# A change to a kernel

A Trainium2 kernel in raw Bass. Each change is traced through the code before it is run; then its result is given, and at the end why.

## The inputs

From the reference program:

~~~python
D_MODEL = 1024
BATCH = 1
SEQ = 256
DEPTH = 2
GRID_W = 64
CTX_LEN = 256
EPS = 1e-6
N_MOD = 6
SSD_EXPAND = 2
D_INNER = SSD_EXPAND * D_MODEL
SSD_HEAD_DIM = 64
SSD_HEADS = D_INNER // SSD_HEAD_DIM
SSD_GROUPS = 8
D_STATE = 128
CONV_K = 5
CHUNK = 128
GN = SSD_GROUPS * D_STATE
CONV_CH = D_INNER + 2 * GN
SSD_IN = D_INNER + CONV_CH + 2 * SSD_HEADS
Q_HEADS = 16
KV_HEADS = 4
Q_PER_KV = Q_HEADS // KV_HEADS
HEAD_DIM = 64
Q_W = Q_HEADS * HEAD_DIM
KV_W = KV_HEADS * HEAD_DIM
WINDOW = 128
BLOCK = 128
ROPE_BASE = 10000.0
AXIS_DIM = HEAD_DIM // 2
ROPE_FREQS = AXIS_DIM // 2
D_FF = 2816
N_EXPERTS = 8
TOP_K = 2
D_FF_EXPERT = 3584
N_SSD = (DEPTH + 1) // 2
N_ATTN = DEPTH // 2
N_DENSE = (DEPTH + 1) // 2
N_MOE = DEPTH // 2
kernel_name = 'hybrid_ssd_swa_moe_dit_block'
F32 = jnp.float32
~~~

The reference program's inputs, by name, type and shape:

~~~text
x: float32 [1, 256, 1024]
c: float32 [1, 1024]
ctx: float32 [1, 256, 1024]
c_ctx: float32 [1024]
w_mod: float32 [2, 1024, 6144]
b_mod: float32 [2, 6144]
norm1_w: float32 [2, 1024]
norm2_w: float32 [2, 1024]
ssd_w_in: float32 [1, 1024, 6208]
ssd_conv_w: float32 [1, 5, 4096]
ssd_conv_b: float32 [1, 4096]
ssd_dt_bias: float32 [1, 2, 32]
ssd_a_log: float32 [1, 2, 32]
ssd_d: float32 [1, 2, 32]
ssd_norm_w: float32 [1, 2048]
ssd_w_out: float32 [1, 2048, 1024]
attn_w_qkv: float32 [1, 1024, 1536]
attn_b_qkv: float32 [1, 1536]
attn_sink: float32 [1, 16]
attn_w_o: float32 [1, 1024, 1024]
attn_b_o: float32 [1, 1024]
ffn_w1: float32 [1, 1024, 2816]
ffn_w3: float32 [1, 1024, 2816]
ffn_w2: float32 [1, 2816, 1024]
moe_router: float32 [1, 1024, 8]
moe_w1: float32 [1, 8, 1024, 3584]
moe_w3: float32 [1, 8, 1024, 3584]
moe_w2: float32 [1, 8, 3584, 1024]
final_norm_w: float32 [1024]
~~~

## The kernel

This version passes the check below. Parts that the changes do not touch are left out, as marked.

~~~python
from contextlib import ExitStack
import numpy as np
import concourse.bass as bass
from concourse import mybir
F32 = mybir.dt.float32
F32R = mybir.dt.float32r
I32 = mybir.dt.int32
U32 = mybir.dt.uint32
ALU = mybir.AluOpType
ACT = mybir.ActivationFunctionType
AX = mybir.AxisListType
P = 128
# ... lines 13 to 34 left out
UNIT = 2048
RAW = 11
# ... lines 37 to 44 left out
def down_units(s):
    return part_width(s) // 256
def expert_stream():
    order = []
    for e in range(E_N):
        order += [("up", e, 0, i) for i in range(up_units(0))]
        if e:
            order += [("down", e - 1, PARTS - 1, i) for i in range(down_units(PARTS - 1))]
        for s in range(1, PARTS):
            order += [("up", e, s, i) for i in range(up_units(s))]
            order += [("down", e, s - 1, i) for i in range(down_units(s - 1))]
    return order + [("down", E_N - 1, PARTS - 1, i) for i in range(down_units(PARTS - 1))]
# ... lines 57 to 67 left out
    order += [("wout", j, h) for j, h in ((1, 0), (0, 1), (1, 1), (2, 0), (2, 1), (3, 0), (3, 1))]
    for b in range(FF_BLOCKS):
        order += [("w1", b, 0), ("mod", 2 * b, 0), ("w3", b, 0), ("mod", 2 * b + 1, 0)]
    order += [("w2", 0, 0), ("mod", 22, 0), ("w2", 0, 1), ("mod", 23, 0), ("w2", 0, 2)]
    order += [("w2", j, h) for j in range(1, 4) for h in range(3)]
    order += [("q", 0, 0), ("q", 1, 0), ("k", 0, 0), ("q", 2, 0), ("q", 3, 0), ("v", 0, 0)]
    return order + [("wo", j, 0) for j in range(4)]
DENSE = dense_stream()
D_AT = {x: n for n, x in enumerate(DENSE)}
SPLITS = [x for x in DENSE if x[0] not in ("mod", "m0")]
SP_AT = {x: n for n, x in enumerate(SPLITS)}
D_RAW = 4
D_HIGH = 2
W0 = 3 * GROUPS
W2_K = ((0, 8), (8, 8), (16, 6))
EARLY = ("x", 0, 0)
MOD_PAIRS = [(p, 4 + p) for p in range(4)] + [(2 * p, 2 * p + 1) for p in range(4, 12)]
def dense_places():
    slot, before, arrived = [], [], []
    last, total, ring = [None] * (D_RAW + 1), [0] * (D_RAW + 1), 0
    for n, unit in enumerate(DENSE):
        u = D_RAW
# ... lines 90 to 96 stand in the diff
        last[u] = n
    return slot, before, arrived
D_SLOT, D_BEFORE, D_ARRIVED = dense_places()
def dense_width(unit):
    return 256 * (W2_K[unit[2]][1] if unit[0] == "w2" else KT)
STREAM = expert_stream()
AT = {x: n for n, x in enumerate(STREAM)}
N_UNITS = len(STREAM)
V_BMOD = 0
V_N1 = 96
V_N2 = 112
V_CB = 128
V_SN = 160
V_BO = 176
V_FIN = 184
V_C = 192
V_CC = 200
V_BQ = 208
V_BK = 216
V_CW = 224
V_SKIP = 384
# ... lines 118 to 130 left out
def shape_constants():
# ... lines 132 to 145 left out
    pos = np.stack([t // 64, t % 64]).astype(np.float32)
    ang = pos[(i % 64) // 32] * inv[i % 16][:, None]
# ... lines 148 to 182 left out
def pack_dense(i):
    out = np.zeros((len(DENSE), P, UNIT), np.float32)
# ... lines 185 to 187 left out
    for n, (kind, j, h) in enumerate(DENSE):
# ... lines 189 to 203 left out
def pack_experts(i):
    out = np.empty((N_UNITS, P, UNIT), np.float32)
    w1, w3, w2 = i["moe_w1"][0], i["moe_w3"][0], i["moe_w2"][0]
    for n, (kind, e, s, j) in enumerate(STREAM):
        if kind == "down":
# ... lines 209 to 219 left out
def backbone(nc, xt_in, vecs, wdt_in, bv_in, fw_in, dense, experts_w, consts, out):
    es = ExitStack()
    with es:
# ... lines 223 to 259 left out
        flag = sb("flag", 8, I32)
# ... lines 261 to 299 left out
        d_raw = [at(f"d_raw{i}", b, UNIT) for i, b in enumerate(d_raw_at)]
# ... lines 301 to 349 left out
        w_raw = [at(f"w_raw{i}", b, UNIT) for i, b in enumerate(raw_at)]
# ... lines 351 to 357 left out
        macc = xT[:, :, 0:256]
# ... lines 359 to 371 left out
        oh1 = a4.take(16).rearrange("p (a e) -> p a e", a=2)
        oh2 = a4.take(16).rearrange("p (a e) -> p a e", a=2)
        comb = a4.take(16).rearrange("p (a e) -> p a e", a=2)
        pos = a4.take(16).rearrange("p (a e) -> p a e", a=2)
        pos2 = a4.take(16).rearrange("p (a e) -> p a e", a=2)
        gts = a4.take(16)
# ... lines 378 to 381 left out
        ps = [es.enter_context(nc.psum_tensor(f"ps{i}", [P, 512], F32)) for i in range(8)]
# ... lines 383 to 396 left out
        S = {}
        for n in """consts_in vecs_in x_in0 x_in1 x_in2 x_in3 wdt_in bv_in tri_in rowb_in reload_in spill_out
# ... lines 399 to 404 left out
            d_in0 d_in1 d_in2 d_in3 d_in4 d_used dhi_done dlo_done ghi_done glo_done hidhi_done hidlo_done
            q_pre q_rot q_t1 qkv_free q_out v_out
            mask_r negs_op s_ps s_mx s_nm s_sk s_ske s_exp s_den s_rd s_pt s_ptc s_pv s_bc o_cp o_fp o_hi o_out at_y
            lg_ps rt_op rt_act rk_ps h2_ps h2_sb flag_done
            g_op ga_ps xhi_done xlo_done gx_ps pg_done msil_done gh_done mt_ps hhi_done hlo_done
            sc_ps macc_op whi_done wlo_done w_used
            unit_in0 unit_in1 unit_in2 unit_in3 unit_in4 unit_in5 unit_in6 unit_in7 unit_in8 unit_in9 unit_in10
            yhi_done ylo_done fw_in xt_ps fin_y fin_v fin_rms fin_o out_done""".split():
            S[n] = sem(n)
        unit_in = [S[f"unit_in{i}"] for i in range(RAW)]
        x_in = [S[f"x_in{i}"] for i in range(4)]
        d_in = [S[f"d_in{i}"] for i in range(D_RAW + 1)]
        block = es.enter_context(nc.Block())
        @block.sync
        def _(sp):
            sp.dma_start(col[:], vecs).then_inc(S["vecs_in"], 16)
            sp.dma_start(cst[:, 0:256], consts[:, 0:256]).then_inc(S["consts_in"], 16)
            sp.dma_start(cst[:, C_IOTA:C_N], consts[:, C_IOTA:C_N]).then_inc(S["band_in"], 16)
            for j in range(4):
                sp.dma_start(xT[:, 2 * j:2 * j + 2, :], xt_in[:, 1024 * j:1024 * j + 1024]
                             .rearrange("p (k t) -> p k t", k=2)).then_inc(x_in[j], 16)
# ... lines 426 to 435 stand in the diff
                else:
                    sp.wait_ge(S["y_ready"], 2 * g)
                for d in range(2):
                    src = scr[d * HEADS + g * HPG:d * HEADS + g * HPG + HPG, :]
                    sp.dma_start(rowb[d], src.unsqueeze(0).to_broadcast([P, HPG, NTOK])).then_inc(S["rowb_in"], 16)
            def keep_group(g):
                sp.wait_ge(S["gT_done"], 2 * g + 2)
                a = gate_slot(2 * g)
                sp.dma_start(kept[:, 1024 * (g - 2):1024 * (g - 1)], gbuf[:, a:a + 2, :].rearrange("p k t -> p (k t)"))\
                    .then_inc(S["spill_out"], 16)
            for n in range(4):
                load_dense(n)
            load_dense(D_AT[EARLY])
            sp.dma_start(wdt, wdt_in).then_inc(S["wdt_in"], 16)
            sp.dma_start(cst[:, 256:C_BAND], consts[:, 256:C_BAND]).then_inc(S["tri_in"], 16)
            for n, unit in enumerate(DENSE):
                if n < 4 or unit == EARLY:
                    continue
                if unit[0] == "m0" and 8 <= unit[1] < 23 and unit[1] % 2:
                    load_rowb((unit[1] - 9) // 2)
                if unit == ("wout", 1, 0):
                    load_rowb(7)
                    sp.wait_ge(S["d_used"], D_AT[("z", 7, 0)] + 1)
                    sp.wait_ge(S["spill_out"], 64)
                    for j in range(2):
                        sp.dma_start(hT[:, 4 * j:4 * j + 4, :], kept[:, 2048 * j:2048 * j + 2048]
                                     .rearrange("p (k t) -> p k t", k=4)).then_inc(S["reload_in"], 16)
                if unit == ("q", 0, 0):
                    sp.wait_ge(S["mod_done"], 36)
                    sp.dma_start(cst[:, C_BAND:C_IOTA], consts[:, C_BAND:C_IOTA]).then_inc(S["band_in"], 16)
                if unit == ("wo", 1, 0):
                    sp.dma_start(vb, bv_in).then_inc(S["bv_in"], 16)
                load_dense(n)
                if unit[0] == "z" and 4 <= unit[1]:
                    keep_group(unit[1] - 2)
            def experts(ps_):
                for i in range(N_UNITS):
                    n = N_UNITS * ps_ + i
                    if n == 5:
                        sp.wait_ge(S["d_used"], len(DENSE))
                    if n == RAW:
                        sp.wait_ge(S["lg_ps"], 1)
                        for h in range(2):
                            sp.dma_start(fw[h][:, 0:512], fw_in[:, 512 * h:512 * h + 512]).then_inc(S["fw_in"], 16)
# ... lines 480 to 488 stand in the diff
            with sp.If(over > 0):
                experts(1)
            for tt in range(2):
                sp.wait_ge(S["fin_o"], 2 * tt + 2)
                sp.dma_start(out[0, tt * P:tt * P + P, :], otm[:, tt, :]).then_inc(S["out_done"], 16)
            sp.wait_ge(S["out_done"], 32)
        @block.gpsimd
        def _(pl):
            for g in range(GROUPS):
                pl.wait_ge(S["rowb_in"], 32 * g + 32)
                if g:
                    pl.wait_ge(S["y_ready"], 2 * g)
                for d in range(2):
                    pl.affine_select(out=seg[d].rearrange("p h (c i) -> p (h c) i", c=NCH),
                                     in_=rowb[d].rearrange("p h (c i) -> p (h c) i", c=NCH),
                                     compare_op=ALU.is_ge, fill=-1e30, base=0,
                                     pattern=[[0, 16], [1 if d == 0 else -1, P]],
                                     channel_multiplier=-1 if d == 0 else 1).then_inc(S["seg_mask"], 1)
        @block.tensor
        def _(pe):
            mm = pe.matmul
# ... lines 510 to 522 left out
            def mod_pair(p, bank):
                for i in range(2):
                    n = D_AT[("m0", MOD_PAIRS[p][i], 0)]
                    pe.wait_ge(d_in[D_SLOT[n]], D_ARRIVED[n])
                    for k in range(KT):
                        c0 = 32 * (k % 4)
                        last = mm(ps[bank][c0:c0 + 32, 256 * i:256 * i + 256], csT[:, k, :],
                                  d_raw[D_SLOT[n]][:, 256 * k:256 * k + 256], start=k < 4, stop=k >= 4)
# ... lines 531 to 537 left out
            def dense_tile(n, i, t):
                si = SP_AT[DENSE[n]]
                c = slice(256 * i + P * t, 256 * i + P * t + P)
                return d_hi[si % D_HIGH][:, c], d_lo[D_SLOT[n]][:, c]
            def dense_wait(n):
                si = SP_AT[DENSE[n]]
# ... lines 544 to 548 left out
            def mod_unit(m):
                n = D_AT[("mod", m, 0)]
                pe.wait_ge(d_in[D_SLOT[n]], D_ARRIVED[n])
                if m:
                    pe.wait_ge(S["mrow_sb"], 12 + m)
                for k in range(KT):
                    c0 = 32 * (k % 4)
                    last = mm(ps[6][c0:c0 + 32, 0:256], csT[:, k, :], d_raw[D_SLOT[n]][:, 256 * k:256 * k + 256],
# ... lines 557 to 567 left out
            def out_part(j, h, ks):
                n = D_AT[("wout", j, h)]
                dense_wait(n)
                for k in ks:
                    pe.wait_ge(S["glo_done"], 1 + next(c for c, (a, w) in enumerate(G_CHUNKS) if a <= k < a + w))
                    top, low, _ = gate_parts(k, 1)
                    for t in range(2):
                        last = thrice(ps[OUT_BANK[2 * j + t]][:], dense_tile(n, k - 8 * h, t), (top, low), k == 0, k == 15)
# ... lines 576 to 804 left out
            for kt in range(4):
                c = slice(kt * P, kt * P + P)
                for k in range(KT):
                    w = slice(256 * k, 256 * k + 256)
                    last = thrice(ps[6 + kt // 2][:, (kt % 2) * 256:(kt % 2) * 256 + 256],
                                  (h_top[:, k, c], h_low_[:, k, c]),
                                  (d_hi[SP_AT[("v", 0, 0)] % D_HIGH][:, w], d_lo[D_SLOT[n]][:, w]), k == 0, k == KT - 1)
# ... lines 812 to 867 left out
                dense_wait(n)
                if j >= 2:
                    pe.wait_ge(S["at_y"], 2 * j - 2)
                for k in range(KT):
                    pe.wait_ge(S["o_out"], k + 1)
                    for t in range(2):
                        last = thrice(ps[2 * (j % 2) + t][:, 0:256], dense_tile(n, k, t), (o_top[:, k, :], o_low[:, k, :]),
                                      k == 0, k == KT - 1)
                last.then_inc(S["d_used"], 1)
            norm_sum(3, NLAT, 256)
            norm_spread(3, NLAT)
            pe.wait_ge(S["n_h"], 8)
            for tt in range(2):
                for k in range(KT):
                    last = mm(ps[0][:, 8 * tt:8 * tt + 8], hT[:, k, 256 + tt * P:256 + tt * P + P], rw[:, k, :],
                              start=k == 0, stop=k == KT - 1)
            last.then_inc(S["lg_ps"], 1)
            for tt in range(2):
                for hf in range(2):
                    for q in range(4):
                        k = 4 * hf + q
# ... lines 889 to 895 stand in the diff
            mm(ps[1][:, 16:24], ones, sel[:, 0, :], start=True, stop=False)
            mm(ps[1][:, 16:24], ones, sel[:, 1, :], start=False, stop=True).then_inc(S["rk_ps"], 1)
            pe.wait_ge(S["h2_sb"], 4)
            for k in range(KT):
                last = mm(ps[2 + k // 4][:, (k % 4) * P:(k % 4) * P + P], modT[:, 1, 40 + k, 1:2].to_broadcast([P, P]), ident,
                          start=True, stop=True)
            last.then_inc(S["h2_ps"], 1)
            def gather(E):
                pe.wait_ge(S["g_op"], 2 * E + 2)
                if E % E_N:
                    pe.wait_ge(S["hlo_done"], PARTS * E - 1)
                elif E:
                    pe.wait_ge(S["macc_op"], 4 * E)
                for k in range(KT):
                    for tt in range(2):
                        last = mm(ps[6 + k // 4][:, (k % 4) * P:(k % 4) * P + P], h2k[:, tt, k * P:k * P + P],
                                  G[:, tt, :], start=tt == 0, stop=tt == 1)
# ... lines 913 to 918 stand in the diff
                    last = mm(ps[6][:, 256:257], G[:, tt, :], comb[:, tt, E % E_N:E % E_N + 1], start=tt == 0, stop=tt == 1)
                last.then_inc(S["gx_ps"], 1)
            def split_mm(o, hi, lo, u, a, first, last):
                mm(o, hi, w_hi[u % HIGH][:, a:a + 512], start=first, stop=False)
                mm(o, hi, w_lo[u % RAW][:, a:a + 512], start=False, stop=False)
                return mm(o, lo, w_hi[u % HIGH][:, a:a + 512], start=False, stop=last)
            def hidden(ps_, e, s):
                E = E_N * ps_ + e
                if s == 0:
                    pe.wait_ge(S["xlo_done"], 2 * E + 2)
                    if E == 0:
                        pe.wait_ge(S["h2_sb"], 5)
                wide = part_width(s) // 512
                for i in range(up_units(s)):
                    u = N_UNITS * ps_ + AT[("up", e, s, i)]
                    pe.wait_ge(S["wlo_done"], u + 1)
                    for q in range(4):
                        k = i if wide == 2 else 2 * i + q // 2
                        bank = q if wide == 2 else 2 * (q % 2)
                        last = split_mm(ps[bank][:], x_hi[:, k, :], x_lo[:, k, :], u, 512 * q, k == 0, k == KT - 1)
                    last.then_inc(S["w_used"], 1)
            def turn_h(E, s):
                pe.wait_ge(S["gh_done"], PARTS * E + s + 1)
                if s == 0 and E:
                    pe.wait_ge(S["hlo_done"], PARTS * E)
                if s == 1 and E:
                    pe.wait_ge(S["macc_op"], 4 * E)
                if s == 2:
                    pe.wait_ge(S["pg_done"], E + 1)
                if s == 3 and E % E_N < E_N - 1:
                    pe.wait_ge(S["xlo_done"], 2 * E + 4)
# ... lines 950 to 961 stand in the diff
                        c = 2 * i + q
                        for hf in range(2):
                            last = split_mm(ps[4 + hf][:], h_hi[:, c * P:c * P + P], h_lo[:, c * P:c * P + P], u,
                                            1024 * q + 512 * hf, s == 0 and c == 0,
                                            s == PARTS - 1 and c == part_width(s) // P - 1)
                    last.then_inc(S["w_used"], 1)
            def scatter(E, j):
                if j == 0:
                    pe.wait_ge(S["pg_done"], E + 1)
                pe.wait_ge(S["ylo_done"], 2 * E + j % 2 + 1)
                if j < 2:
                    pe.wait_ge(S["hlo_done"], PARTS * E + PARTS + (1 if E % E_N < E_N - 1 else 0))
                else:
                    pe.wait_ge(S["macc_op"], 4 * E + j - 1)
                tt, hf = j // 2, j % 2
                for n, part in enumerate((ye_hi, ye_lo)):
                    last = mm(ps[6 + j % 2][:], Pg[:, tt * P:tt * P + P], part[:, 512 * hf:512 * hf + 512],
                              start=n == 0, stop=n == 1)
                last.then_inc(S["sc_ps"], 1)
            def experts(ps_):
                gather(E_N * ps_)
                for e in range(E_N):
                    E = E_N * ps_ + e
                    hidden(ps_, e, 0)
                    if e:
                        down(ps_, e - 1, 3)
                    turn_h(E, 0)
                    hidden(ps_, e, 1)
# ... lines 990 to 999 stand in the diff
                    down(ps_, e, 1)
                    turn_h(E, 2)
                    hidden(ps_, e, 3)
                    if e + 1 < E_N:
                        gather(E + 1)
                    down(ps_, e, 2)
                    turn_h(E, 3)
                down(ps_, E_N - 1, 3)
                for j in range(4):
                    scatter(E_N * ps_ + E_N - 1, j)
            experts(0)
            pe.wait_ge(S["flag_done"], 1)
            over = pe.value_load(flag[0:1, 0:1], min_val=0, max_val=1)
            with pe.If(over > 0):
                experts(1)
            for j in range(4):
                tt, hf = j // 2, j % 2
                for q in range(4):
                    last = pe.transpose(ps[j][:, q * P:q * P + P], xT[:, 4 * hf + q, 256 + tt * P:256 + tt * P + P], ident)
                last.then_inc(S["xt_ps"], 1)
        @block.scalar
        def _(act):
# ... lines 1022 to 1062 left out
            def dense_high(si):
                n = D_AT[SPLITS[si]]
                u = D_SLOT[n]
                act.wait_ge(d_in[u], D_ARRIVED[n])
                if si >= D_HIGH:
                    act.wait_ge(S["d_used"], D_AT[SPLITS[si - D_HIGH]] + 1)
                w = dense_width(SPLITS[si])
                A(d_hi[si % D_HIGH][:, 0:w], d_raw[u][:, 0:w], ACT.Copy).then_inc(S["dhi_done"], 1)
# ... lines 1071 to 1295 left out
                if qt:
                    act.wait_ge(S["s_sk"], t + 1)
                    A(v[:, 12:16], v[:, 12:16], ACT.Exp).then_inc(S["s_ske"], 1)
            def copy_pt(i):
                for a in range(2):
                    act.wait_ge(S["s_pt"], 2 * i + a + 1)
                    if i >= 2:
                        act.wait_ge(S["s_pv"], i - 1)
                    A(pT[i % 2][a], ps[2 + a][:], ACT.Copy).then_inc(S["s_ptc"], 1)
            def o_high(t):
                act.wait_ge(S["o_fp"], t + 1)
                A(o_top[:, t, :], osum[t % 2], ACT.Copy).then_inc(S["o_hi"], 1)
            for i in range(17):
                if i < 16:
                    exp_pair(i)
                if i:
                    copy_pt(i - 1)
                if i % 2 and i >= 5:
                    o_high(i // 2 - 2)
            o_high(6)
            o_high(7)
            dense_high(W0 + 50)
# ... lines 1318 to 1324 stand in the diff
            def x_high(E):
                act.wait_ge(S["ga_ps"], E + 1)
                for j in range(2):
                    A(x_hi[:, 4 * j:4 * j + 4, :], ps[6 + j][:], ACT.Copy).then_inc(S["xhi_done"], 1)
            def silu(ps_, e, s):
                act.wait_ge(S["w_used"], N_UNITS * ps_ + AT[("up", e, s, up_units(s) - 1)] + 1)
                n = PARTS * (E_N * ps_ + e) + s
                if n:
                    act.wait_ge(S["mt_ps"], n)
                for j in range(part_width(s) // 512):
                    A(gh[:, 512 * j:512 * j + 512], ps[j][:], ACT.Silu).then_inc(S["msil_done"], 1)
            def h_high(E, s):
                act.wait_ge(S["mt_ps"], PARTS * E + s + 1)
                for j in range(part_width(s) // 512):
                    A(h_hi[:, 512 * j:512 * j + 512], ps[6 + j][:], ACT.Copy).then_inc(S["hhi_done"], 1)
            def ye_high(ps_, e):
                act.wait_ge(S["w_used"], N_UNITS * ps_ + AT[("down", e, PARTS - 1, 1)] + 1)
                E = E_N * ps_ + e
                act.wait_ge(S["pg_done"], E + 1)
                if E:
                    act.wait_ge(S["sc_ps"], 4 * E)
                for hf in range(2):
# ... lines 1347 to 1353 left out
                A(Pg[:], ps[6][:, 0:256], ACT.Copy).then_inc(S["pg_done"], 1)
            def experts(ps_):
                for n, (kind, e, s, i) in enumerate(STREAM):
                    E = E_N * ps_ + e
                    if ps_ or n >= 3:
                        high(N_UNITS * ps_ + n)
                    if kind == "up" and s == 1 and i == 1:
                        silu(ps_, e, 0)
                    if kind == "up" and s == 1 and i == 4:
                        if e:
                            ye_high(ps_, e - 1)
                        h_high(E, 0)
                    if kind == "down" and i == 3:
                        silu(ps_, e, s + 1)
                        if s == 1:
                            place_copy(E)
                        if s == 2 and e + 1 < E_N:
                            x_high(E + 1)
                    if kind == "up" and s >= 2 and i == 3:
                        h_high(E, s - 1)
                    if kind == "up" and s == 0 and i == 3 and e:
                        h_high(E - 1, 3)
# ... lines 1376 to 1382 stand in the diff
            for n in range(4):
                act.wait_ge(S["h2_ps"], n + 1)
                tt, hf = n // 2, n % 2
                A(h2k[:, tt, hf * 512:hf * 512 + 512], ps[2 + n][:], ACT.Copy).then_inc(S["h2_sb"], 1)
            act.wait_ge(S["h2_ps"], 5)
            for hf in range(2):
                last = A(gate_row[:, 512 * hf:512 * hf + 512], ps[2 + hf][:], ACT.Copy)
            last.then_inc(S["h2_sb"], 1)
            high(1)
            high(2)
            x_high(0)
            experts(0)
            act.wait_ge(S["flag_done"], 1)
            over = act.value_load(flag[0:1, 0:1], min_val=0, max_val=1)
            with act.If(over > 0):
                x_high(E_N)
                experts(1)
            for tt in range(2):
                act.wait_ge(S["fin_y"], 2 * tt + 2)
                A(osq, otm[:, tt, :], ACT.Square, accum_out=fin[:, tt:tt + 1]).then_inc(S["fin_rms"], 1)
                act.wait_ge(S["fin_rms"], 2 * tt + 1)
                A(fin[:, 2 + tt:3 + tt], fin[:, tt:tt + 1], ACT.Sqrt, bias=eps, scale=1.0 / D).then_inc(S["fin_rms"], 1)
        @block.vector
        def _(dv):
            TS, TT, STT = dv.tensor_scalar, dv.tensor_tensor, dv.scalar_tensor_tensor
            def norm_inverse(j, lat=False):
                dv.wait_ge(S["n_rs"], j + 1)
                r = slice(0, 64 if lat else P)
                dv.reciprocal(rs[r, 0:P], rs[r, 0:P]).then_inc(S["n_rinv"], 1)
                dv.wait_ge(S["n_bc"], j + 1)
            def norm_dve(j, lat=False):
                t0, nt = (256, 256) if lat else (0, 512)
                norm_inverse(j, lat)
                for k in range(KT):
                    TT(hT[:, k, t0:t0 + nt], xT[:, k, t0:t0 + nt], ps[7][:, 0:nt], ALU.mult).then_inc(S["n_mul"], 1)
            def norm_split(j):
                norm_inverse(j)
                for k in range(KT + 2):
                    if k < KT:
                        TT(hT[:, k, :], xT[:, k, :], ps[7][:], ALU.mult).then_inc(S["n_mul"], 1)
# ... lines 1423 to 1426 left out
            def dense_low(si):
                n = D_AT[SPLITS[si]]
                u, w = D_SLOT[n], dense_width(SPLITS[si])
                dv.wait_ge(S["dhi_done"], si + 1)
                TT(d_lo[u][:, 0:w], d_raw[u][:, 0:w], d_hi[si % D_HIGH][:, 0:w].bitcast(F32), ALU.subtract)\
                    .then_inc(S["dlo_done"], 1)
            def gate_low(c):
                a, w = G_CHUNKS[c]
                dv.wait_ge(S["ghi_done"], c + 1)
                top, low, src = gate_parts(a, w)
                TT(low, src, top.bitcast(F32), ALU.subtract).then_inc(S["glo_done"], 1)
# ... lines 1438 to 1441 left out
            def mod_out_1(m):
                dv.wait_ge(S["modt_ps"], 12 + m + 1)
                TT(modT[:, 1, 2 * m:2 * m + 2, :], ps[7][:, 0:4].rearrange("p (m r) -> p m r", m=2),
                   vc(V_BMOD + 48 + 2 * m, 2).unsqueeze(2).to_broadcast([P, 2, 2]), ALU.add).then_inc(S["mod_done"], 1)
            def alphas(j, l, scale, wrow):
                STT(alpha[:, j], modT[:, l, scale * 8:scale * 8 + 8, :], 1.0,
                    vc(wrow, 8).unsqueeze(2).to_broadcast([P, 8, 2]), ALU.add, ALU.mult).then_inc(S["alpha_done"], 1)
# ... lines 1449 to 1452 left out
            def mod_out(p):
                dv.wait_ge(S["modt_ps"], p + 1)
                if p < 4:
                    dst = modT[:, 0, 0:16, :].rearrange("p (s k) r -> p s k r", s=2)[:, :, 2 * p:2 * p + 2, :]
                    bias = vc(V_BMOD, 16).rearrange("p (s k) -> p s k", s=2)[:, :, 2 * p:2 * p + 2]
                    TT(dst, ps[3 + p % 2][:, 0:8].rearrange("p (s k r) -> p s k r", s=2, k=2),
                       bias.unsqueeze(3).to_broadcast([P, 2, 2, 2]), ALU.add).then_inc(S["mod_done"], 1)
                else:
                    TT(modT[:, 0, 4 * p:4 * p + 4, :], ps[4][:, 0:8].rearrange("p (m r) -> p m r", m=4),
                       vc(V_BMOD + 4 * p, 4).unsqueeze(2).to_broadcast([P, 4, 2]), ALU.add).then_inc(S["mod_done"], 1)
            def first_alpha(p):
                dv.wait_ge(S["mod_done"], p + 1)
                STT(alpha[:, 0, 2 * p:2 * p + 2, :], modT[:, 0, 8 + 2 * p:10 + 2 * p, :], 1.0,
                    vc(V_N1 + 2 * p, 2).unsqueeze(2).to_broadcast([P, 2, 2]), ALU.add, ALU.mult)\
# ... lines 1467 to 1475 left out
            for q in range(2):
                r = slice(64 * q, 64 * q + 64)
                last = TT(dcol[r, :], dbc[r, q:32:2], dbc[r, 32 + q:64:2], ALU.add)
            last.then_inc(S["dcol_op"], 1)
            dv.wait_ge(S["n_rs"], 1)
            dv.reciprocal(rs[:, 0:P], rs[:, 0:P]).then_inc(S["n_rinv"], 1)
# ... lines 1482 to 1485 left out
            for k in range(KT):
                TT(hT[:, k, :], xT[:, k, :], ps[7][:], ALU.mult).then_inc(S["n_mul"], 1)
# ... lines 1488 to 1502 left out
            TS(v, ps[6][0:64, :], dtb, None, ALU.add).then_inc(S["dt_v"], 1)
            dv.wait_ge(S["dt_act"], 3)
            TS(w, e, 1.0, None, ALU.add).then_inc(S["dt_v"], 1)
# ... lines 1506 to 1513 left out
            link(TS(w, w, -1.0, None, ALU.add))
            link(TS(a_, w, 0.0, None, ALU.is_equal))
            link(TT(w, w, a_, ALU.add))
            link(TT(a_, a_, e, ALU.mult))
            link(dv.reciprocal(w, w))
            link(TT(lw, lw, w, ALU.mult))
            link(TT(lw, lw, e, ALU.mult))
            link(TT(lw, lw, a_, ALU.add))
            link(STT(dt_, v, 0.0, lw, ALU.max, ALU.add))
            TS(a_, dt_, nega, -1.0, ALU.mult, ALU.mult).then_inc(S["dt_dve"], 1)
            def conv_row(g, t):
                return 2 * g + t if t < 2 else 16 + 8 * (t - 2) + g
            def convolve(g, bc):
                base = 16 * g + 8 * bc
                for i, k in enumerate((0, 1, 3, 4)):
                    for q in range(2):
# ... lines 1530 to 1535 left out
                        STT(dst, raw[:, t, :, k:k + 256], vc(V_CW + 32 * k + conv_row(g, t)), dst, ALU.mult, ALU.add)\
                            .then_inc(S["conv_step"], 1)
            def group_inverse(g):
                dv.wait_ge(S["grs_done"], g + 1)
                dv.reciprocal(grs, grs).then_inc(S["grinv_done"], 1)
            def finish(g):
# ... lines 1542 to 1544 left out
                for t in range(2):
                    r = 2 * g + t
                    STT(gbuf[:, gate_slot(r), :], yb[:, t, :], vc(V_SN + r), ps[5][:], ALU.mult, ALU.mult)\
# ... lines 1548 to 1550 left out
            def token_scales(g):
# ... lines 1552 to 1554 left out
                for d in range(2):
                    a = per_token(tail, d, g).unsqueeze(3).to_broadcast([P, NCH, HPG, HD])
                    TT(xtl[d].rearrange("p c (h q) -> p c h q", h=HPG), xtok.rearrange("p c (h q) -> p c h q", h=HPG),
                       a, ALU.mult).then_inc(S["xs_ready"], 1)
            def merge(g):
                dv.wait_ge(S["e_done"], 2 * g + 2)
                TT(seg[0], seg[0], seg[1], ALU.add).then_inc(S["m_add"], 1)
            def carried(g):
                for i, (d, c) in enumerate(CARRIED):
                    dv.wait_ge(S["er_done"], 3 * g + i + 1)
                    v = rowb[d][:, :, c]
                    TT(v, v, cx[:, 3, c].unsqueeze(1).to_broadcast([P, HPG, v.shape[2]]), ALU.mult)\
                        .then_inc(S["ce_done"], 1)
            def decayed(g):
                dv.wait_ge(S["m_add"], g + 1)
                dv.wait_ge(S["tok_evac"], 4 * g + 4)
                TT(seg[0], seg[0], cbT.unsqueeze(1).to_broadcast([P, HPG, NTOK]), ALU.mult).then_inc(S["m_done"], 1)
            def state_ops(g):
# ... lines 1573 to 1579 left out
                for lvl in range(2):
                    pair = (((0, 1 + lvl), lvl, 1 + lvl), ((1, (0, 3)[lvl]), 3 + lvl, 4 + lvl))
                    for (d, ch), s0, s1 in pair:
                        dv.wait_ge(S["st_op"], n)
                        a = per_token(dec, d, g)[:, ch, :].unsqueeze(2).to_broadcast([P, HPG, HD])
                        TT(stt_[:, s1, :].rearrange("p (h q) -> p h q", h=HPG),
                           stt_[:, s0, :].rearrange("p (h q) -> p h q", h=HPG), a, ALU.mult).then_inc(S["st_op"], 1)
                    n = n + 2
                    for (d, ch), s0, s1 in pair:
                        dv.wait_ge(S["st_op"], n)
                        TT(stt_[:, s1, :], stt_[:, s1, :], adds[(d, ch)], ALU.add).then_inc(S["st_op"], 1)
                    n = n + 2
            def skip(g):
                for t in range(2):
                    TS(yb[:, t, :], cx[:, t, :], dcol[:, 2 * g + t:2 * g + t + 1], None, ALU.mult)\
                        .then_inc(S["sk_done"], 1)
            def gated(g):
                dv.wait_ge(S["sk_done"], 2 * g + 2)
                for t in range(2):
                    dv.wait_ge(S["y_ready"], 2 * g + t + 1)
                    TT(yb[:, t, :], yb[:, t, :], ps[6 + t][:], ALU.add).then_inc(S["ys_done"], 1)
                for t in range(2):
                    dv.wait_ge(S["ys_done"], 2 * g + t + 1)
                    dv.wait_ge(S["gemm_evac"], 6 * g + 5 + t)
                    TT(yb[:, t, :], yb[:, t, :], zs[:, t, :], ALU.mult).then_inc(S["yg_done"], 1)
# ... lines 1605 to 1608 left out
            TS(nb, dtk, 1e-37, None, ALU.max).then_inc(S["nb_op"], 1)
# ... lines 1610 to 1617 left out
            TT(tail, tail, dtk, ALU.mult).then_inc(S["ac_tail"], 1)
# ... lines 1619 to 1665 left out
            def residual(k, bank, l, gate):
                for r in range(2):
                    v = xT[:, k, r * 256:r * 256 + 256]
                    last = STT(v, ps[bank][:, r * 256:r * 256 + 256], modT[:, l, gate * 8 + k, r:r + 1], v,
                               ALU.mult, ALU.add)
# ... lines 1671 to 1686 left out
            for b in range(FF_BLOCKS):
# ... lines 1688 to 1692 left out
                for q in range(2):
                    dv.wait_ge(S["ff_sil"], 2 * b + q + 1)
                    TT(sil[q][:], sil[q][:], ps[2 + q][:], ALU.mult).then_inc(S["ff_mul"], 1)
# ... lines 1696 to 1719 left out
            def rope(n):
# ... lines 1721 to 1726 left out
                TT(rt[n % 2], ps[2 + n % 2][:, 0:256], sinb, ALU.mult).then_inc(S["q_t1"], 1)
                TT(v, v, cosb, ALU.mult).then_inc(S["qkv_free"], 1)
                dv.wait_ge(S["qkv_free"], n + 1)
                TT(v, v, rt[n % 2], ALU.add).then_inc(S["q_out"], 1)
# ... lines 1731 to 1738 left out
            for kt in range(4):
                TT(vtk[:, kt, :], ps[6 + kt // 2][:, (kt % 2) * 256:(kt % 2) * 256 + 256], vb, ALU.add)\
# ... lines 1741 to 1744 left out
            TS(negs, sinkc, -1.0, None, ALU.mult).then_inc(S["negs_op"], 1)
            dv.wait_ge(S["negs_op"], 1)
            def maxima(i):
                t, qt = i // 2, i % 2
                v = stat[t % 2]
                for a in range(2):
# ... lines 1751 to 1754 left out
                    dv.reduce_max(v[:, 4 + c:5 + c], ps[((0, 1), (6, 7))[i % 2][a]][:], AX.X).then_inc(S["s_mx"], 1)
# ... lines 1756 to 1758 left out
                    TS(v[:, c:c + 1], v[:, 4 + c:5 + c], -0.125, negs[:, head:head + 1], ALU.mult, ALU.min)\
                        .then_inc(S["s_nm"], 1)
                if qt:
# ... lines 1762 to 1764 left out
                    TT(v[:, 12:16].rearrange("p (q a) -> p q a", q=2), v[:, 0:4].rearrange("p (q a) -> p q a", q=2), sink2,
                       ALU.add).then_inc(S["s_sk"], 1)
            def denominators(t):
                v = stat[t % 2]
                dv.wait_ge(S["s_ske"], t + 1)
                TT(v[:, 8:12], v[:, 8:12], v[:, 12:16], ALU.add).then_inc(S["s_den"], 1)
                dv.wait_ge(S["s_den"], t + 1)
                dv.reciprocal(v[:, 16:20], v[:, 8:12]).then_inc(S["s_rd"], 1)
            def o_sum(t):
# ... lines 1774 to 1780 left out
                TT(osum[t % 2], osum[t % 2], b[:, 256:512], ALU.mult).then_inc(S["o_fp"], 1)
# ... lines 1782 to 1790 left out
                if i % 2 == 0 and i >= 4:
                    o_sum(i // 2 - 2)
                if i % 2 and i >= 5:
                    o_lower(i // 2 - 2)
            denominators(7)
            o_sum(6)
            o_lower(6)
            o_sum(7)
            o_lower(7)
            dense_low(W0 + 50)
            dense_low(W0 + 51)
            for k in range(KT):
                dv.wait_ge(S["d_used"], D_AT[("wo", k // 2, 0)] + 1)
                if k >= 2:
                    dv.wait_ge(S["xres"], 16 + k - 1)
                TS(rt[k % 2], ps[k % 4][:, 0:256], vc(V_BO + k), modT[:, 1, 16 + k, 1:2], ALU.add, ALU.mult)\
                    .then_inc(S["at_y"], 1)
                dv.wait_ge(S["at_y"], k + 1)
                v = xT[:, k, 256:512]
                TT(v, v, rt[k % 2], ALU.add).then_inc(S["xres"], 1)
            norm_dve(3, lat=True)
            def low(n):
# ... lines 1813 to 1825 stand in the diff
            dv.max_index(idx[:, 0, :], mx8[:, 0, :], logit[:, 0, :])
            rlink(dv.max_index(idx[:, 1, :], mx8[:, 1, :], logit[:, 1, :]))
            rlink(dv.tensor_copy(idf, idx))
            rlink(TT(gts[:, 0:2], mx8[:, :, 1], mx8[:, :, 0], ALU.subtract))
            for tt in range(2):
# ... lines 1831 to 1854 stand in the diff
                e = E % E_N
                for tt in range(2):
                    TS(G[:, tt, :], iota, pv[:, tt, e:e + 1], None, ALU.is_equal).then_inc(S["g_op"], 1)
            def x_low(E):
                for j in range(2):
                    dv.wait_ge(S["xhi_done"], 2 * E + j + 1)
                    TT(x_lo[:, 4 * j:4 * j + 4, :], ps[6 + j][:].rearrange("p (k s) -> p k s", k=4),
                       x_hi[:, 4 * j:4 * j + 4, :].bitcast(F32), ALU.subtract).then_inc(S["xlo_done"], 1)
            def gate(E, s):
                at = 7 * E + 2 * s
                for j in range(part_width(s) // 512):
                    dv.wait_ge(S["msil_done"], at + j + 1)
                    g = gh[:, 512 * j:512 * j + 512]
                    last = TT(g, g, ps[2 + j][:], ALU.mult)
                last.then_inc(S["gh_done"], 1)
            def h_low(E, s):
                at = 7 * E + 2 * s
                for j in range(part_width(s) // 512):
                    dv.wait_ge(S["hhi_done"], at + j + 1)
                    c = slice(512 * j, 512 * j + 512)
                    last = TT(h_lo[:, c], ps[6 + j][:], h_hi[:, c].bitcast(F32), ALU.subtract)
                last.then_inc(S["hlo_done"], 1)
            def ye_low(E):
                for hf in range(2):
                    dv.wait_ge(S["yhi_done"], 2 * E + hf + 1)
                    c = slice(hf * 512, hf * 512 + 512)
                    STT(ye_lo[:, c], ps[4 + hf][:], gsl[:, 0:1], ye_hi[:, c].bitcast(F32), ALU.mult, ALU.subtract)\
                        .then_inc(S["ylo_done"], 1)
            def collect(E, j):
                dv.wait_ge(S["sc_ps"], 4 * E + j + 1)
                v = macc[:, 2 * j:2 * j + 2, :]
                TT(v, v, ps[6 + j % 2][:].rearrange("p (a t) -> p a t", a=2), ALU.add).then_inc(S["macc_op"], 1)
            def experts(ps_, pv):
                for n, (kind, e, s, i) in enumerate(STREAM):
                    E = E_N * ps_ + e
                    if ps_ or n >= 3:
                        low(N_UNITS * ps_ + n)
# ... lines 1892 to 1894 left out
                        if e:
                            ye_low(E - 1)
                        h_low(E, 0)
                    if kind == "down" and i == 3:
                        gate(E, s + 1)
                        if s == 0 and e:
                            collect(E - 1, 0)
                            collect(E - 1, 1)
                        if s == 2 and e + 1 < E_N:
                            x_low(E + 1)
                    if kind == "up" and s == 2 and i == 1 and e:
                        collect(E - 1, 2)
                        collect(E - 1, 3)
                    if kind == "up" and s >= 2 and i == 3:
                        h_low(E, s - 1)
                        if s == 3 and e + 1 < E_N:
                            masks(E + 1, pv)
                    if kind == "up" and s == 0 and i == 3 and e:
                        h_low(E - 1, 3)
                h_low(E_N * ps_ + E_N - 1, 3)
                ye_low(E_N * ps_ + E_N - 1)
# ... lines 1916 to 1924 stand in the diff
            with dv.If(over > 0):
                masks(E_N, pos2)
                x_low(E_N)
                experts(1, pos2)
                dv.wait_ge(S["macc_op"], 64)
            def part(v, j):
                return v[:, 512 * (j % 2):512 * (j % 2) + 512].rearrange("p (a t) -> p a t", a=2)
            for j in range(4):
                v = macc[:, 2 * j:2 * j + 2, :]
                TT(v, v, part(gate_row, j), ALU.mult).then_inc(S["fin_v"], 1)
                dv.wait_ge(S["fin_v"], j + 1)
                dv.wait_ge(S["xt_ps"], j + 1)
                TT(part(otm[:, j // 2, :], j), ps[j][:].rearrange("p (a t) -> p a t", a=2), v, ALU.add).then_inc(S["fin_y"], 1)
            dv.wait_ge(S["fw_in"], 32)
            for tt in range(2):
                dv.wait_ge(S["fin_rms"], 2 * tt + 2)
                dv.reciprocal(fin[:, 4 + tt:5 + tt], fin[:, 2 + tt:3 + tt]).then_inc(S["fin_v"], 1)
                dv.wait_ge(S["fin_v"], tt + 5)
                for hf in range(2):
                    v = otm[:, tt, 512 * hf:512 * hf + 512]
                    STT(v, v, fin[:, 4 + tt:5 + tt], fw[hf][:, 0:512], ALU.mult, ALU.mult).then_inc(S["fin_o"], 1)
# ... lines 1946 to 1972 left out
~~~

## The check

Each version is built for the chip and then run in the instruction-level simulator with its race detector on. The run must end, and the outputs must be finite and agree with the reference within bounds. A version can fail by a data race, a semaphore race, a deadlock, NaN or inf, wrong values, a read of memory that it has not written, or a refusal by the build. The simulator fills memory that was never written with NaN and refuses most reads of bytes that still belong to an earlier tile. The race detector takes semaphore waits and drains, with what follows from them, as order. Queue order serves between TensorE's matmuls and transposes, except in the row-tile case below; on another engine it does not order a compute instruction's write after an earlier compute instruction's read, whatever the distance. It also counts as data races, when nothing orders them, two engines on one PSUM bank and 32-partition quadrant, reads included; two matmuls from different row tiles of one tiling mode into one bank and quadrant; and two Pool instructions in which different Q7 cores both read or both write the same 16 partitions, the cores being counted from each operand's start partition. A wait on an engine's compute instruction covers its earlier compute instructions. Most reads of SBUF or PSUM bytes last written under another tensor's name are refused, padding included.

## Change 1, to the kernel above

~~~diff
--- before.py
+++ after.py
@@ -90,7 +90,7 @@
         if unit != EARLY:
             u = ring % D_RAW
             ring += 1
-        total[u] += 32
+        total[u] += 16
         slot.append(u)
         before.append(last[u])
         arrived.append(total[u])
@@ -426,10 +426,8 @@
             def load_dense(n):
                 if D_BEFORE[n] is not None:
                     sp.wait_ge(S["d_used"], D_BEFORE[n] + 1)
-                w = dense_width(DENSE[n]) // 2
-                for i in range(2):
-                    sp.dma_start(d_raw[D_SLOT[n]][:, i * w:i * w + w], dense[n, :, i * w:i * w + w])\
-                        .then_inc(d_in[D_SLOT[n]], 16)
+                w = dense_width(DENSE[n])
+                sp.dma_start(d_raw[D_SLOT[n]][:, 0:w], dense[n, :, 0:w]).then_inc(d_in[D_SLOT[n]], 16)
             def load_rowb(g):
                 if g == 0:
                     sp.wait_ge(S["scr_out"], 16)
@@ -480,9 +478,7 @@
                     if n >= RAW:
                         sp.wait_ge(S["w_used"], n - RAW + 1)
                     u = n % RAW
-                    for h in range(2):
-                        sp.dma_start(w_raw[u][:, 1024 * h:1024 * h + 1024], experts_w[i, :, 1024 * h:1024 * h + 1024])\
-                            .then_inc(unit_in[u], 16)
+                    sp.dma_start(w_raw[u][:], experts_w[i]).then_inc(unit_in[u], 16)
             experts(0)
             sp.wait_ge(S["flag_done"], 1)
             over = sp.value_load(flag[0:1, 0:1], min_val=0, max_val=1)
@@ -889,7 +885,7 @@
                         last = pe.transpose(ps[2 + 2 * tt + hf][:, q * P:q * P + P],
                                             hT[:, k, 256 + tt * P:256 + tt * P + P], ident)
                     last.then_inc(S["h2_ps"], 1)
-            pe.wait_ge(S["rt_op"], 12)
+            pe.wait_ge(S["rt_op"], 10)
             mm(ps[1][:, 0:8], tris, sel[:, 0, :], start=True, stop=True)
             mm(ps[1][:, 8:16], tris, sel[:, 1, :], start=True, stop=False)
             mm(ps[1][:, 8:16], ones, sel[:, 0, :], start=False, stop=True)
@@ -913,6 +909,7 @@
                 last.then_inc(S["ga_ps"], 1)
             def place(E):
                 pe.wait_ge(S["hlo_done"], PARTS * E + 2)
+                pe.wait_ge(S["rt_op"], 18)
                 for tt in range(2):
                     pe.transpose(ps[6][:, tt * P:tt * P + P], G[:, tt, :], ident)
                 for tt in range(2):
@@ -950,12 +947,12 @@
                 for c in range(part_width(s) // P):
                     last = pe.transpose(ps[6 + c // 4][:, (c % 4) * P:(c % 4) * P + P], gh[:, c * P:c * P + P], ident)
                 last.then_inc(S["mt_ps"], 1)
-            def down(ps_, e, s):
+            def down(ps_, e, s, units=None):
                 E = E_N * ps_ + e
                 pe.wait_ge(S["hlo_done"], PARTS * E + s + 1)
                 if s == 0 and E:
                     pe.wait_ge(S["ylo_done"], 2 * E)
-                for i in range(down_units(s)):
+                for i in units or range(down_units(s)):
                     u = N_UNITS * ps_ + AT[("down", e, s, i)]
                     pe.wait_ge(S["wlo_done"], u + 1)
                     for q in range(2):
@@ -990,10 +987,11 @@
                     if e:
                         scatter(E - 1, 0)
                         scatter(E - 1, 1)
-                    down(ps_, e, 0)
+                    down(ps_, e, 0, (0, 1))
                     if e:
                         scatter(E - 1, 2)
                         scatter(E - 1, 3)
+                    down(ps_, e, 0, (2, 3))
                     turn_h(E, 1)
                     hidden(ps_, e, 2)
                     place(E)
@@ -1318,7 +1316,7 @@
             dense_high(W0 + 51)
             norm_act(3, 1, 3, lat=True)
             def high(n):
-                act.wait_ge(unit_in[n % RAW], 32 * (n // RAW + 1))
+                act.wait_ge(unit_in[n % RAW], 16 * (n // RAW + 1))
                 if n >= HIGH:
                     act.wait_ge(S["w_used"], n - HIGH + 1)
                 A(w_hi[n % HIGH][:], w_raw[n % RAW][:], ACT.Copy).then_inc(S["whi_done"], 1)
@@ -1376,7 +1374,7 @@
                 h_high(E_N * ps_ + E_N - 1, 3)
                 ye_high(ps_, E_N - 1)
             high(0)
-            act.wait_ge(S["rt_op"], 6)
+            act.wait_ge(S["rt_op"], 7)
             for tt in range(2):
                 last = A(gts[:, tt:tt + 1], gts[:, tt:tt + 1], ACT.Exp)
             last.then_inc(S["rt_act"], 1)
@@ -1813,13 +1811,14 @@
                 dv.wait_ge(S["whi_done"], n + 1)
                 TT(w_lo[n % RAW][:], w_raw[n % RAW][:], w_hi[n % HIGH][:].bitcast(F32), ALU.subtract)\
                     .then_inc(S["wlo_done"], 1)
-            dv.wait_ge(S["lg_ps"], 1)
             r = 0
             def rlink(ins):
                 nonlocal r
                 r += 1
                 ins.then_inc(S["rt_op"], 1)
                 dv.wait_ge(S["rt_op"], r)
+            rlink(dv.memset(macc, 0.0))
+            dv.wait_ge(S["lg_ps"], 1)
             rlink(dv.tensor_copy(logit, ps[0][:, 0:16].rearrange("p (a e) -> p a e", a=2)))
             rlink(dv.max(mx8[:, 0, :], logit[:, 0, :]))
             rlink(dv.max(mx8[:, 1, :], logit[:, 1, :]))
@@ -1831,24 +1830,24 @@
                 TS(oh1[:, tt, :], iota8, idf[:, tt, 0:1], None, ALU.is_equal)
             rlink(TS(oh2[:, 0, :], iota8, idf[:, 0, 1:2], None, ALU.is_equal))
             rlink(TS(oh2[:, 1, :], iota8, idf[:, 1, 1:2], None, ALU.is_equal))
-            dv.wait_ge(S["rt_act"], 1)
-            rlink(TS(gts[:, 2:4], gts[:, 0:2], 1.0, None, ALU.add))
-            rlink(dv.reciprocal(gts[:, 4:6], gts[:, 2:4]))
-            rlink(TT(gts[:, 6:8], gts[:, 0:2], gts[:, 4:6], ALU.mult))
             rlink(TT(sel, oh1, oh2, ALU.add))
-            for tt in range(2):
-                TS(oh1[:, tt, :], oh1[:, tt, :], gts[:, 4 + tt:5 + tt], None, ALU.mult)
-            rlink(dv.memset(macc, 0.0))
-            for tt in range(2):
-                rlink(STT(comb[:, tt, :], oh2[:, tt, :], gts[:, 6 + tt:7 + tt], oh1[:, tt, :], ALU.mult, ALU.add))
-            low(0)
             dv.wait_ge(S["rk_ps"], 1)
             rlink(STT(pos, ps[1][:, 0:16].rearrange("p (a e) -> p a e", a=2), 1.0, sel, ALU.add, ALU.mult))
             rlink(TS(pos, pos, -1.0, None, ALU.add))
-            rlink(TS(pos2, pos, -128.0, None, ALU.add))
-            rlink(dv.reduce_max(gts[:, 8:9], ps[1][:, 16:24], AX.X))
-            rlink(TS(gts[:, 9:10], gts[:, 8:9], 128.0, None, ALU.is_gt))
-            dv.tensor_copy(flag[:, 0:1], gts[:, 9:10]).then_inc(S["flag_done"], 1)
+            def gate_columns():
+                dv.wait_ge(S["rt_act"], 1)
+                rlink(TS(gts[:, 2:4], gts[:, 0:2], 1.0, None, ALU.add))
+                rlink(dv.reciprocal(gts[:, 4:6], gts[:, 2:4]))
+                rlink(TT(gts[:, 6:8], gts[:, 0:2], gts[:, 4:6], ALU.mult))
+                for tt in range(2):
+                    last = TS(oh1[:, tt, :], oh1[:, tt, :], gts[:, 4 + tt:5 + tt], None, ALU.mult)
+                rlink(last)
+                for tt in range(2):
+                    rlink(STT(comb[:, tt, :], oh2[:, tt, :], gts[:, 6 + tt:7 + tt], oh1[:, tt, :], ALU.mult, ALU.add))
+                rlink(TS(pos2, pos, -128.0, None, ALU.add))
+                rlink(dv.reduce_max(gts[:, 8:9], ps[1][:, 16:24], AX.X))
+                rlink(TS(gts[:, 9:10], gts[:, 8:9], 128.0, None, ALU.is_gt))
+                dv.tensor_copy(flag[:, 0:1], gts[:, 9:10]).then_inc(S["flag_done"], 1)
             def masks(E, pv):
                 if E:
                     dv.wait_ge(S["gx_ps"], E)
@@ -1916,9 +1915,11 @@
                 for j in range(4):
                     collect(E_N * ps_ + E_N - 1, j)
             masks(0, pos)
+            low(0)
             low(1)
             low(2)
             x_low(0)
+            gate_columns()
             experts(0, pos)
             dv.wait_ge(S["macc_op"], 32)
             over = dv.value_load(flag[0:1, 0:1], min_val=0, max_val=1)
~~~

### Trace

**Step 1. Hunks in order.**
- `total[u]` grows by 16 per dense unit, and `load_dense` issues one DMA of width `w` per unit. Touches `d_raw`, `d_in`, `D_ARRIVED`.
- Expert units load by one DMA into `w_raw[u]`, adding 16 to `unit_in[u]`.
- PE's wait before the rank matmuls becomes `rt_op` 10. Touches `sel`, `ps[1]`.
- `place` gains a wait for `rt_op` 18. Touches `comb`, `ps[6]`.
- `down` takes `units`. `down(ps_, e, 0)` is split around scatters 2 and 3. Touches `ps[4]` to `ps[7]`, `macc_op`, `w_used`.
- `high` waits for 16 per round. ACT's Exp waits for `rt_op` 7.
- DVE: the `macc` memset goes first and `sel` and `pos` move earlier. The gate columns, `comb`, `pos2`, the `reduce_max` of `ps[1][:, 16:24]` and the flag move into `gate_columns()`, called after `x_low(0)`. `low(0)` moves after `masks(0, pos)`.

**Step 2. Dense DMA counts.** The first unit in slot 0 has `D_ARRIVED` = 16 and its one DMA adds 16; the next unit in that slot has 32. The `EARLY` slot ends at 16. The widths are 2048, or 1536 for the w2 tail with 6 blocks, and `dense[n, :, 0:w]` matches the destination. The printed readers wait for `D_ARRIVED[n]`. A reload waits on `d_used` for the previous user of the slot. Some consumers of `d_in` may stand in lines left out; the printed ones agree.

**Step 3. Expert DMA counts.** `w_raw[u]` is [128, 2048] and so is `experts_w[i]`. `high(0)` waits for 16. `high(11)` waits for 16 * 2 = 32, and its load waited for `w_used` >= 1. Could two DMAs in flight share a semaphore? The reuse of slot `u` follows the consumption of its previous unit, which itself followed full arrival. The Trainium skill's DMA page says that only the full 16 means all data landed, and each wait asks for a full multiple.

**Step 4. Numbers of `rt_op`.** New count: memset 1, logit 2, the maxima 3 and 4, second max_index 5, idf 6, gts subtract 7, oh2 8 and 9, sel 10, pos 11 and 12. Inside `gate_columns`: add 13, reciprocal 14, product 15, scaled oh1 16, comb 17 and 18, pos2 19, reduce_max 20, is_gt 21. ACT needs `gts[:, 0:2]`, which is 7, as waited. PE needs `sel`, which is 10, as waited. `place` needs `comb`, which is 18, as waited. The unlinked oh1 writes precede the link at 8, whose wait covers earlier DVE instructions before `sel` reads them. Both scaled oh1 halves are covered by 16.

**Step 5. Memset of `macc` before `lg_ps`.** `macc` is `xT[:, :, 0:256]`. The last norm works on tokens 256 to 511 only (`lat=True`), as do the PE transposes at the end. Does an earlier reader of the context half remain open? The full-width norm reads preceded the projections, and DVE has since waited for `d_used` of every `wo` unit. ACT's and PE's parts of that norm are in lines left out, but they feed `n_rs` and `n_bc`, which `norm_inverse` waits for. This closes on the printed waits.

**Step 6. The split `down`: can it deadlock?** Take E = 1. PE runs `hidden(.., 1)`, scatters 0 and 1, down units 0 and 1, then `scatter(0, 2)`, which waits for `macc_op` >= 1. That comes from `collect(0, 0)`, run by DVE after `low` of unit ("down", 1, 0, 3) and after `gate(1, 1)`. That `low` needs `high(n)`, which waits for `w_used` >= n - HIGH + 1.
HIGH is in a line left out. However, `high(1)` and `high(2)` are issued before `x_high(0)`, and PE's first unit waits for `xlo_done`, so HIGH must be at least 3 for the passing code to run. With HIGH = 3, unit down 0 must be consumed, and it was. `silu(.., 1)` waits for the last up unit of part 1 and for `mt_ps` = 5, both done. `collect(0, 0)` and `collect(0, 1)` then run, so scatters 2 and 3 proceed on `macc_op` 1 and 2.
`turn_h(1, 1)` waits for `macc_op` >= 4. `collect(0, 2)` and `collect(0, 3)` follow `low` of ("up", 1, 2, 1), whose `high` needs down unit 2, three back. PE runs units 2 and 3 before `turn_h`. No cycle forms. Scatters use banks 6 and 7, so the open accumulation in banks 4 and 5 keeps its bits. The tuple `(0, 1)` is truthy, so `units or range(...)` takes it, and the `w_used` order is still the stream order. For the last expert, E = 7, the same trips hold.

**Step 7. `low(0)` moved behind `rk_ps`.** PE's `rk_ps` matmuls need only `rt_op` 10. ACT's `high(0)` needs only the load. `gather(0)` needs `g_op` 2 from `masks(0, pos)`, which comes after `pos` at 12. `x_low(0)` needs ACT's `x_high(0)`, which follows the h2 copies. No loop is found.

**Step 8. The moved read of `ps[1]`.** DVE's sequence is now `masks`, `low(0)`, `low(1)`, `low(2)`, `x_low(0)`, then `gate_columns()`, with `rlink(dv.reduce_max(gts[:, 8:9], ps[1][:, 16:24], AX.X))` as `rt_op` 20. Who writes bank 1 next? `hidden(0, 0, 0)`. The offsets `7 * E + 2 * s` in `gate` make parts 0 to 2 two 512-blocks wide, so `wide` = 2 and `bank = q`. Unit 0 with q = 1 writes `ps[1][:]` with `k == 0`, a start matmul over all 512 columns and all partitions.

**Step 9. Does anything order that write after the read?** PE's waits before it are `xlo_done` >= 2, `h2_sb` >= 5 and `wlo_done` >= 1. The second `x_low(0)` increment precedes `gate_columns`. `low(0)` gives `wlo_done` 1 and also precedes it. `h2_sb` 5 comes from ACT, which waits for `h2_ps` and earlier for `rt_op` 7. The `gather(0)` wait, `g_op` >= 2, is earlier still. Nothing asks for `rt_op` 20 or for `flag_done`. `place(0)` waits only for 18 and comes after `hidden(0, 0, 2)`.
Units 1 and 2 wait for `wlo_done` 2 and 3, also before `gate_columns`. Unit 3 is the first whose `low` follows it. So three units of bank 1 writes are unordered with the read. In the old order the read came before `x_low(0)`, which closed it. The Trainium skill's PSUM page says that a TensorE write and a VectorE read on one bank and quadrant collide whatever the columns, and here the columns overlap too.

**Step 10. Other accesses of the moved block.** `comb`, `oh1`, `gts` and `pos2` have DVE readers after their links, and PE reads `comb` after 18. `flag` is read after `flag_done`, or by DVE after the experts pass. The STT of `pos` on `ps[1][:, 0:16]` stays before `x_low(0)`, so it is ordered before the bank's reuse.

**Step 11. Weighing.** The DMA counts, link numbers and split `down` hold up. The delayed `reduce_max` on `ps[1]` against the first `hidden` matmuls is unordered on every schedule, and the race detector should report it. A spoiled maximum could also set the flag wrongly, but that would be a consequence of the same race. The forecast is a data race on PSUM bank 1.

Verdict before the run: it fails with a data race (chance of passing: 4 in 100).

### Result

The version failed with a data race.

~~~text
PsumBankConflict: PSUM bank conflict (core 0): DVE READ(ps1) and the earlier PE WRITE(ps1) both use PSUM bank 1, partitions 0-31, and nothing orders them: the earlier instruction is PE instruction #5326 and engine DVE is only synchronized with PE instructions through #5308.
Prior Instruction I-7960 :  PE Matmult out=[dt.float32@ps1_set:[[512, 128], [1, 512]]] in=[dt.float32r@w_hi1_119_set+512:[[2048, 128], [1, 512]], dt.float32r@x_lo_125_set+128:[[1024, 128], [1, 128]]] start_tensor_calc=False stop_tensor_calc=False tile_size=(128, 128) tile_position=(0, 0) 
Current Instruction I-24002 : DVE TensorReduce wait:S[rt_op]>=19 out=[dt.float32@area_66_set+15000:[[27680, 128], [1, 1]]] in=[dt.float32@ps1_set+16:[[512, 128], [1, 8]]] op=AluOpType.max axis=AxisListType.X  update:S[rt_op]++1
~~~

## Trying a fix

Steps 8 and 9 found this. The refused DVE read is `rt_op` link 20, whose own wait is 19. PE #5326 belongs to expert unit 1, q = 1, k = 1: `w_hi1` at +512, `x_lo` at +128. DVE knows PE only through #5308. The read must precede `x_low(0)`.

~~~diff
--- before.py
+++ after.py
@@ -910,5 +910,5 @@
             def place(E):
                 pe.wait_ge(S["hlo_done"], PARTS * E + 2)
-                pe.wait_ge(S["rt_op"], 18)
+                pe.wait_ge(S["rt_op"], 19)
                 for tt in range(2):
                     pe.transpose(ps[6][:, tt * P:tt * P + P], G[:, tt, :], ident)
@@ -1835,4 +1835,5 @@
             rlink(STT(pos, ps[1][:, 0:16].rearrange("p (a e) -> p a e", a=2), 1.0, sel, ALU.add, ALU.mult))
             rlink(TS(pos, pos, -1.0, None, ALU.add))
+            rlink(dv.reduce_max(gts[:, 8:9], ps[1][:, 16:24], AX.X))
             def gate_columns():
                 dv.wait_ge(S["rt_act"], 1)
@@ -1846,5 +1847,4 @@
                     rlink(STT(comb[:, tt, :], oh2[:, tt, :], gts[:, 6 + tt:7 + tt], oh1[:, tt, :], ALU.mult, ALU.add))
                 rlink(TS(pos2, pos, -128.0, None, ALU.add))
-                rlink(dv.reduce_max(gts[:, 8:9], ps[1][:, 16:24], AX.X))
                 rlink(TS(gts[:, 9:10], gts[:, 8:9], 128.0, None, ALU.is_gt))
                 dv.tensor_copy(flag[:, 0:1], gts[:, 9:10]).then_inc(S["flag_done"], 1)
~~~

The maximum becomes link 13, before both `xlo_done` increments that `hidden(0, 0, 0)` awaits, so every bank 1 read is ordered before its reuse. The second `comb` write moves from link 18 to 19, and `place` follows it; the waits for 7 and 10 stand. The gate columns stay late. The remaining risk is a fault later in the expert passes that the stop hid, such as in the split `down`, whose waits form no cycle on recount. Chance of passing: 90 in 100.

The patched version passed the check.

The pass confirms that the earlier `reduce_max` closes the race and that `place` waiting for 19 holds; the patched version was not run on a chip. It cures the fault. One link, the maximum, leaves the delayed block; the rest stays. "The read must precede `x_low(0)`" is too strong: a wait for `rt_op` 20 in `hidden` when `E == 0` would also order it, holding PE behind `gate_columns()`.

## Why change 1 failed

The deciding rule stands in the check and in the Trainium skill's PSUM page: two engines on one bank and quadrant need an order between them, a read included. Before the change the maximum was issued ahead of `x_low(0)`, so PE's `xlo_done` wait covered it, since a wait on an engine's compute instruction covers its earlier compute instructions.

By that page a chip is harmed too: an overlap raises `PSUM_COLLISION` and spoils reads. Even without overlap, where PE's write comes first the maximum would be taken from matmul sums, and `flag` with it (not run).

The trace in hindsight. The forecast was right. Step 9 decided it, by listing PE's waits and finding none that reaches `rt_op` 20.

One slip: step 10 says "`comb`, `oh1`, `gts` and `pos2` have DVE readers after their links", but the only printed reader of `comb` is PE in `place`. It does not touch the verdict.

Steps 2 and 5 rested partly on left-out lines, step 6 inferred a bound on `HIGH`, and the widths in step 8 were inferred from `7 * E + 2 * s`. The patched version keeps the single DMAs, the early memset and the split `down`, so its pass settles those doubts in the simulator.

To carry over. When a DVE read of a PSUM bank is moved later, find the next TensorE write to that bank and quadrant, and check that a wait of PE at or before it can be met only once the read is done: by the read's own increment, by that of a DVE compute instruction or drain issued after it, or by a chain of waits that starts from one of these.
